# Prologue normalisation order, scratch-slot choice for the K/V/Q splits, and a staged final norm

A Trainium2 kernel in Tile, reviewed for correctness before it was run.

## The reference

~~~python
import jax, jax.numpy as jnp
from jax import lax
import numpy as np
D_MODEL = 1024
BATCH = 1
SEQ = 1024
DEPTH = 1
DEC_BATCH = 1
DEC_SEQ = 32
PAST_LEN = 512
CHUNK = 64
WINDOW = 128
N_HEADS = 8
N_KV_HEADS = 2
HEAD_DIM = 64
ATT_W = N_HEADS * HEAD_DIM
KV_W = N_KV_HEADS * HEAD_DIM
CONV_W = 512
CONV_K = 3
X_HEADS = 4
X_HEAD_DIM = 128
X_W = X_HEADS * X_HEAD_DIM
N_MEM = 256
N_BRANCH = 3
EPS = 1e-6
SPLIT_SIZES = (ATT_W, KV_W, KV_W, ATT_W, CONV_W, CONV_W, CONV_W, CONV_W, X_W, X_W, N_BRANCH * D_MODEL)
IN_W = sum(SPLIT_SIZES)
SPLIT_POINTS = tuple(int(p) for p in np.cumsum(SPLIT_SIZES)[:-1])
kernel_name = 'hybrid_swa_sink_shortconv_memxattn_stream_step'
def rmsnorm(x, g):
    x32 = x.astype(jnp.float32)
    y = x32 * lax.rsqrt(jnp.mean(x32 * x32, axis=-1, keepdims=True) + EPS)
    return (y * g.astype(jnp.float32)).astype(x.dtype)
def alibi_slopes(n):
    return jnp.power(2.0, -8.0 * jnp.arange(1, n + 1, dtype=jnp.float32) / n)
def band_attention(q, kb, vb, qpos, kpos, valid, sink):
    B, N, Q, H, D = q.shape
    G = H // N_KV_HEADS
    qg = q.reshape(B, N, Q, N_KV_HEADS, G, D)
    s = jnp.einsum('bnqkgd,bnskd->bnkgqs', qg, kb).astype(jnp.float32) * (D ** -0.5)
    dist = jnp.abs(qpos[:, :, None] - kpos[:, None, :]).astype(jnp.float32)
    slope = alibi_slopes(H).reshape(N_KV_HEADS, G)[None, None, :, :, None, None]
    s = s - slope * dist[None, :, None, None, :, :]
    s = jnp.where(valid[None, :, None, None, None, :], s, -jnp.inf)
    sink_b = sink.astype(jnp.float32).reshape(N_KV_HEADS, G)[None, None, :, :, None, None]
    m = jnp.maximum(jnp.max(s, axis=-1, keepdims=True), sink_b)
    p = jnp.exp(s - m)
    p = p / (jnp.sum(p, axis=-1, keepdims=True) + jnp.exp(sink_b - m))
    o = jnp.einsum('bnkgqs,bnskd->bnqkgd', p.astype(vb.dtype), vb)
    return o.reshape(B, N, Q, H * D)
def prompt_window_attention(q, k, v, sink):
    B, S = q.shape[:2]
    nc = S // CHUNK
    lb = WINDOW // CHUNK
    pad = ((0, 0), (WINDOW, 0), (0, 0), (0, 0))
    kp = jnp.pad(k, pad).reshape(B, nc + lb, CHUNK, N_KV_HEADS, HEAD_DIM)
    vp = jnp.pad(v, pad).reshape(B, nc + lb, CHUNK, N_KV_HEADS, HEAD_DIM)
    kb = jnp.concatenate([kp[:, j:j + nc] for j in range(lb + 1)], axis=2)
    vb = jnp.concatenate([vp[:, j:j + nc] for j in range(lb + 1)], axis=2)
    qb = q.reshape(B, nc, CHUNK, N_HEADS, HEAD_DIM)
    c0 = jnp.arange(nc)[:, None] * CHUNK
    qpos = c0 + jnp.arange(CHUNK)[None, :]
    kpos = c0 - WINDOW + jnp.arange((lb + 1) * CHUNK)[None, :]
    o = band_attention(qb, kb, vb, qpos, kpos, kpos >= 0, sink)
    return o.reshape(B, S, ATT_W)
def sample_window_attention(q, k, v, ck, cv, sink):
    B, T = q.shape[:2]
    W = ck.shape[1]
    kb = jnp.concatenate([ck, k], axis=1)[:, None]
    vb = jnp.concatenate([cv, v], axis=1)[:, None]
    qpos = (PAST_LEN + jnp.arange(T))[None, :]
    kpos = (PAST_LEN - W + jnp.arange(W + T))[None, :]
    valid = jnp.ones((1, W + T), dtype=bool)
    o = band_attention(q[:, None], kb, vb, qpos, kpos, valid, sink)
    return o.reshape(B, T, ATT_W)
def conv3(up, w, b):
    T = up.shape[1] - (CONV_K - 1)
    return sum(up[:, j:j + T] * w[j] for j in range(CONV_K)) + b
def memory_kv(mem, g, wk, wv):
    B, M = mem.shape[:2]
    mn = rmsnorm(mem, g)
    mk = (mn @ wk).reshape(B, M, X_HEADS, X_HEAD_DIM)
    mv = (mn @ wv).reshape(B, M, X_HEADS, X_HEAD_DIM)
    return mk, mv
def cross_attention(q, mk, mv):
    B, T = q.shape[:2]
    s = jnp.einsum('bthd,bmhd->bhtm', q, mk).astype(jnp.float32) * (X_HEAD_DIM ** -0.5)
    p = jax.nn.softmax(s, axis=-1).astype(mv.dtype)
    return jnp.einsum('bhtm,bmhd->bthd', p, mv).reshape(B, T, X_W)
def split_inputs(x, g, w):
    return jnp.split(rmsnorm(x, g) @ w, SPLIT_POINTS, axis=-1)
def merge_branches(attn, ga, conv, bb, gb, xattn, gx, mg, w_pa, w_pb, w_px, w_out):
    ya = (attn * jax.nn.silu(ga)) @ w_pa
    yb = (bb * conv * jax.nn.silu(gb)) @ w_pb
    yx = (xattn * jax.nn.silu(gx)) @ w_px
    sa, sb, sx = jnp.split(jax.nn.sigmoid(mg), N_BRANCH, axis=-1)
    return (sa * ya + sb * yb + sx * yx) @ w_out
def setup_inputs(seed: int = 0) -> dict:
    key = jax.random.key(seed)
    ks = jax.random.split(key, 24)
    f32 = jnp.float32
    win = min(WINDOW, PAST_LEN)
    nrm = lambda k, shape, s: (jax.random.normal(k, shape, f32) * s).astype(f32)
    return {
        'x_prompt': nrm(ks[0], (BATCH, SEQ, D_MODEL), 1.0),
        'x_sample': nrm(ks[1], (DEC_BATCH, DEC_SEQ, D_MODEL), 1.0),
        'cache_attn_k': nrm(ks[2], (DEPTH, DEC_BATCH, win, N_KV_HEADS, HEAD_DIM), 1.0),
        'cache_attn_v': nrm(ks[3], (DEPTH, DEC_BATCH, win, N_KV_HEADS, HEAD_DIM), 1.0),
        'cache_conv': nrm(ks[4], (DEPTH, DEC_BATCH, CONV_K - 1, CONV_W), 1.0),
        'cache_mem_k': nrm(ks[5], (DEPTH, DEC_BATCH, N_MEM, X_HEADS, X_HEAD_DIM), 1.0),
        'cache_mem_v': nrm(ks[6], (DEPTH, DEC_BATCH, N_MEM, X_HEADS, X_HEAD_DIM), 1.0),
        'mem_prompt': nrm(ks[7], (BATCH, N_MEM, D_MODEL), 1.0),
        'norm_g': 1.0 + nrm(ks[8], (DEPTH, D_MODEL), 0.02),
        'w_in': nrm(ks[9], (DEPTH, D_MODEL, IN_W), D_MODEL ** -0.5),
        'attn_sink': nrm(ks[10], (DEPTH, N_HEADS), 0.5),
        'w_pa': nrm(ks[11], (DEPTH, ATT_W, D_MODEL), ATT_W ** -0.5),
        'conv_w': nrm(ks[12], (DEPTH, CONV_K, CONV_W), CONV_K ** -0.5),
        'conv_b': nrm(ks[13], (DEPTH, CONV_W), 0.01),
        'w_pb': nrm(ks[14], (DEPTH, CONV_W, D_MODEL), CONV_W ** -0.5),
        'mem_norm_g': 1.0 + nrm(ks[15], (DEPTH, D_MODEL), 0.02),
        'w_mk': nrm(ks[16], (DEPTH, D_MODEL, X_W), D_MODEL ** -0.5),
        'w_mv': nrm(ks[17], (DEPTH, D_MODEL, X_W), D_MODEL ** -0.5),
        'w_px': nrm(ks[18], (DEPTH, X_W, D_MODEL), X_W ** -0.5),
        'w_out': nrm(ks[19], (DEPTH, D_MODEL, D_MODEL), D_MODEL ** -0.5),
        'final_g': 1.0 + nrm(ks[20], (D_MODEL,), 0.02),
    }
def reference(x_prompt, x_sample, cache_attn_k, cache_attn_v, cache_conv, cache_mem_k, cache_mem_v,
              mem_prompt, norm_g, w_in, attn_sink, w_pa, conv_w, conv_b, w_pb, mem_norm_g,
              w_mk, w_mv, w_px, w_out, final_g):
    xp = x_prompt
    xs = x_sample
    Bp, S = xp.shape[:2]
    Bs, T = xs.shape[:2]
    win_p = min(WINDOW, S)
    pk, pv, pc, pmk, pmv = [], [], [], [], []
    sk, sv, sc = [], [], []
    for l in range(DEPTH):
        q, k, v, ga, bb, cc, hh, gb, xq, gx, mg = split_inputs(xp, norm_g[l], w_in[l])
        q = q.reshape(Bp, S, N_HEADS, HEAD_DIM)
        k = k.reshape(Bp, S, N_KV_HEADS, HEAD_DIM)
        v = v.reshape(Bp, S, N_KV_HEADS, HEAD_DIM)
        attn = prompt_window_attention(q, k, v, attn_sink[l])
        up = jnp.pad(cc * hh, ((0, 0), (CONV_K - 1, 0), (0, 0)))
        conv = conv3(up, conv_w[l], conv_b[l])
        mk, mv = memory_kv(mem_prompt, mem_norm_g[l], w_mk[l], w_mv[l])
        xattn = cross_attention(xq.reshape(Bp, S, X_HEADS, X_HEAD_DIM), mk, mv)
        xp = xp + merge_branches(attn, ga, conv, bb, gb, xattn, gx, mg, w_pa[l], w_pb[l], w_px[l], w_out[l])
        pk.append(k[:, S - win_p:])
        pv.append(v[:, S - win_p:])
        pc.append(up[:, up.shape[1] - (CONV_K - 1):])
        pmk.append(mk)
        pmv.append(mv)
        q, k, v, ga, bb, cc, hh, gb, xq, gx, mg = split_inputs(xs, norm_g[l], w_in[l])
        q = q.reshape(Bs, T, N_HEADS, HEAD_DIM)
        k = k.reshape(Bs, T, N_KV_HEADS, HEAD_DIM)
        v = v.reshape(Bs, T, N_KV_HEADS, HEAD_DIM)
        attn = sample_window_attention(q, k, v, cache_attn_k[l], cache_attn_v[l], attn_sink[l])
        up = jnp.concatenate([cache_conv[l].astype(cc.dtype), cc * hh], axis=1)
        conv = conv3(up, conv_w[l], conv_b[l])
        xattn = cross_attention(xq.reshape(Bs, T, X_HEADS, X_HEAD_DIM), cache_mem_k[l], cache_mem_v[l])
        xs = xs + merge_branches(attn, ga, conv, bb, gb, xattn, gx, mg, w_pa[l], w_pb[l], w_px[l], w_out[l])
        sk.append(k)
        sv.append(v)
        sc.append(up[:, up.shape[1] - (CONV_K - 1):])
    y_prompt = rmsnorm(xp, final_g)
    y_sample = rmsnorm(xs, final_g)
    return (y_prompt, y_sample,
            jnp.stack(pk), jnp.stack(pv), jnp.stack(pc), jnp.stack(pmk), jnp.stack(pmv),
            jnp.stack(sk), jnp.stack(sv), jnp.stack(sc))
_drawn_inputs = setup_inputs
def setup_inputs(seed=0):
    import zlib
    import numpy as np
    out = dict(_drawn_inputs(seed))
    spreads = {}
    factors = {'attn_sink': 8.0,
     'conv_b': 8.0,
     'mem_norm_g': 8.174,
     'final_g': 8.72,
     'cache_attn_k': 2.996}
    for name, (base, spread) in spreads.items():
        noise = np.random.default_rng([zlib.crc32(name.encode()), seed]).standard_normal(out[name].shape)
        drawn = base * np.exp(spread * noise) if base else spread * noise
        out[name] = __import__('jax').numpy.asarray(drawn.astype(out[name].dtype))
    for name, factor in factors.items():
        out[name] = (out[name] * factor).astype(out[name].dtype)
    return out
~~~

## The kernel before

This version passed the check below.

Parts that the change does not touch are left out, as marked.

~~~python
import numpy as np
import concourse.bass as bass
import concourse.tile as tile
from concourse import mybir
F32 = mybir.dt.float32
F32R = mybir.dt.float32r
AF = mybir.ActivationFunctionType
ALU = mybir.AluOpType
AX = mybir.AxisListType
PSUM = bass.MemoryType.PSUM
DRAM = bass.MemoryType.DRAM
D = 1024
NP = 1024
NS = 32
NT = NP + NS
H = 264
CH = 352
NCH = 3
EPS = 1e-6
BIG = 1e30
XS = 128.0 ** -0.5
T_K, T_V, T_Q, T_GA, T_XQ, T_GX = 0, 1, 2, 6, 10, 14
T_CC, T_HH, T_BB, T_GB, T_MG = 18, 22, 26, 30, 34
C_G, C_MG, C_HALF, C_ONE, C_NSL, C_FG, C_IDENT, C_W = 0, 8, 16, 17, 18, 20, 28, 156
B11, T2, B21, T1, T3, B22, T4 = range(7)
def stream_kernel(tc, A, O):
# ... lines 27 to 29 left out
    with ExitStack() as ctx:
        sb = ctx.enter_context(tc.tile_pool(name="sb", bufs=1))
        sm = ctx.enter_context(tc.tile_pool(name="sm", bufs=2))
        dr = ctx.enter_context(tc.tile_pool(name="dr", bufs=1, space=DRAM))
        pp = ctx.enter_context(tc.tile_pool(name="pp", bufs=1, space=PSUM))
        pq = ctx.enter_context(tc.tile_pool(name="pq", bufs=4, space=PSUM))
# ... lines 36 to 38 left out
        def dram(name, shape, dt=F32):
            return dr.tile(shape, dt, name=name, tag=name)
# ... lines 41 to 46 left out
        def half(tag, name, dt=F32, bufs=2, shape=(128, 528)):
            return sb.tile(list(shape), dt, name=name, tag=tag, bufs=bufs)
# ... lines 49 to 51 left out
        def bank2(name, i=None):
            if i is None:
                i = turns[0] = 1 - turns[0]
            return pp.tile([128, 2, 512], F32, name=name, tag=f"P{i}")
        def bank(name, shape=(128, 512)):
            return pq.tile(list(shape), F32, name=name, tag="Q")
        def xslot(i, name, dt=F32, n=NT):
            return sb.tile([128, n], dt, name=name, tag=f"X{i}")
        cst = sb.tile([128, C_W], F32, name="cst")
# ... lines 61 to 70 left out
        def sub_lo(eng, lo, x, hi):
            eng.tensor_tensor(out=lo, in0=x, in1=hi.bitcast(F32), op=ALU.subtract)
        def mm3(out, lh, ll, rh, rl, first, last, free=False):
            pe.matmul(out, lh, rh, start=first, stop=False, skip_group_check=free)
            pe.matmul(out, lh, rl, start=False, stop=False, skip_group_check=free)
            pe.matmul(out, ll, rh, start=False, stop=last, skip_group_check=free)
        def raw_load(src, name, width=512):
            r = sb.tile([128, width], F32, name=name, tag="raw", bufs=5)
# ... lines 79 to 81 left out
        def w_pair(src, name, eng=None):
            n = src.shape[1]
            hi = sb.tile([128, n], F32R, name=f"wh{name}", tag="whi", bufs=4)
            lo = sb.tile([128, n], F32R, name=f"wl{name}", tag="wlo", bufs=4)
# ... lines 86 to 88 left out
        class Weights:
# ... lines 90 to 94 left out
            def comb(self, i, a, b, op):
                s = sb.tile([128, 512], F32, name=f"S{i}_{self.nm}", tag="S", bufs=3)
# ... lines 97 to 128 left out
        XA = [[[None, None] for _ in range(7)] for _ in range(2)]
        def quad(t, s, cs):
            if len(cs) == 2:
                return t[:, s * 528:(s + 1) * 528].rearrange("p (c h) -> p c h", c=2)
            return t[:, s * H:(s + 1) * H]
        def pv(ps, cs):
            return ps[:, :, :H] if len(cs) == 2 else ps[:, 0, :H]
        def flat(t, cs):
            return t[:, 0:528].rearrange("p (c h) -> p c h", c=2) if len(cs) == 2 else t[:, 0:H]
        def product(ps, cs, j, w, first, last):
            for i, c in enumerate(cs):
                for k in range(4):
# ... lines 141 to 153 left out
        gn = [0]
        def group(nm, cs, out_tile, c11, done):
            st = {}
            gn[0] += 1
            one_ = gn[0] % 2
            turns[0] = one_
            def acc(nm_, i):
                if len(cs) == 1 and nm_ in ("pa", "pc"):
                    return bank(f"{nm_}{nm}", (128, 1, 512))
                return bank2(f"{nm_}{nm}", i)
            def total(tile, s, ps, first):
                q = quad(st[tile], s, cs)
                dve.tensor_tensor(out=q, in0=pv(ps, cs), in1=flat(st["u2"], cs) if first else q, op=ALU.add)
            def s0():
                st["a"], st["b"] = out_tile(0), out_tile(1)
                st["pa"] = acc("pa", one_)
                product(st["pa"], cs, B11, pair(), True, True)
                st["u2"] = half("u2", f"u2{nm}")
                act.copy(flat(st["u2"], cs), pv(st["pa"], cs))
            def s1():
                p = acc("pb", 1 - one_)
                product(p, cs, T2, pair(), True, True)
                u = flat(st["u2"], cs)
                dve.tensor_tensor(out=u, in0=pv(p, cs), in1=u, op=ALU.add)
            def s2():
                product(st["pa"], cs, B21, pair(), False, True)
                c11(quad(st["a"], 0, cs), pv(st["pa"], cs))
            def s3():
                st["pc"] = acc("pc", 1 - one_)
                product(st["pc"], cs, T1, pair(), True, True)
                total("b", 1, st["pc"], True)
            def s4():
                st["pd"] = acc("pd", one_)
                product(st["pd"], cs, T3, pair(), True, True)
                total("b", 1, st["pd"], False)
            def s5():
                product(st["pc"], cs, B22, pair(), False, True)
                total("a", 1, st["pc"], True)
                done(0, st["a"])
            def s6():
                product(st["pd"], cs, T4, pair(), False, True)
                total("b", 0, st["pd"], True)
                done(1, st["b"])
            return [s0, s1, s2, s3, s4, s5, s6]
        def o_tile(nm):
            return lambda i: sb.tile([128, NT], F32, name=f"o{nm}_{i}", tag="O", bufs=4)
        def in_pieces(fa, fb):
            return [A["w_in"][x] for x in (2 * fa, 2 * fb, 2 * fb + 1, 2 * fa + 1)]
        c0, c1, both = (0,), (1,), (0, 1)
        def tanh_half(out, x):
            act.activation(out, x, AF.Tanh, scale=0.5)
        def one_plus(out, t, x):
            dve.scalar_tensor_tensor(out=out, in0=t, scalar=1.0, in1=x, op0=ALU.add, op1=ALU.mult)
        def split_out(dst, x, scale, nm, n):
            hi = half("pth", f"eh{nm}", F32R)[:, :n]
            lo = half("ptl", f"el{nm}", F32R)[:, :n]
            act.activation(hi, x, AF.Copy, scale=scale)
            dve.scalar_tensor_tensor(out=lo, in0=x, scalar=scale, in1=hi.bitcast(F32), op0=ALU.mult, op1=ALU.subtract)
            move(out=dst(0), in_=hi)
            move(out=dst(1), in_=lo)
        def q_group(nm, t, dst, scale):
            def done(i, o):
                for s in range(2):
                    sl = slice(s * 528, (s + 1) * 528)
                    split_out(lambda l: dst[t + i, l][:, sl], o[:, sl], scale, f"{nm}{i}{s}", 528)
            return group(nm, both, o_tile(nm), act.copy, done)
        def gate_group(nm, t, dst):
            def done(i, o):
                for s in range(2):
                    x = o[:, s * 528:(s + 1) * 528]
                    g = s2_tile(f"g{nm}{i}{s}")
                    tanh_half(g, x)
                    one_plus(x, g, x)
                move(out=dst[t + i], in_=o)
            return group(nm, both, o_tile(nm), act.copy, done)
        CV = {}
        def conv_in_group(f):
            def tap(acc, n, dst, src):
                dve.scalar_tensor_tensor(out=acc[:, dst], in0=src, scalar=cw[:, f, n:n + 1], in1=acc[:, dst],
                                         op0=ALU.mult, op1=ALU.add)
            def taps(u, acc):
                for a, b in ((0, NP), (NP, NT)):
                    for n, d in ((1, 1), (0, 2)):
                        tap(acc, n, slice(a + d, b), u[:, a:b - d])
                tap(acc, 0, slice(NP, NP + 2), cw[:, f, 4:6])
                tap(acc, 1, slice(NP, NP + 1), cw[:, f, 5:6])
            def done(i, o):
                if i == 0:
                    CV["cc"] = o
                    return
                u, acc = CV["cc"], o
                dve.tensor_tensor(out=u, in0=u, in1=o, op=ALU.mult)
                pool.tensor_copy(nco[:, f, 0:2], u[:, NP - 2:NP])
                pool.tensor_copy(nco[:, f, 2:4], u[:, NT - 2:NT])
                CV["acc"] = acc
                defer(1, lambda: act.activation(acc, u, AF.Identity, scale=cw[:, f, 2:3], bias=cw[:, f, 3:4]))
                defer(2, lambda: taps(u, acc))
            return group(f"ch{f}", both, o_tile(f"ch{f}"), act.copy, done)
        def conv_out_group(f):
            def done(i, o):
                acc = CV["acc"]
                if i == 0:
                    pool.tensor_tensor(out=acc, in0=acc, in1=o, op=ALU.mult)
                    return
                for s in range(2):
                    sl = slice(s * 528, (s + 1) * 528)
                    g = s2_tile(f"gb{f}{s}")
                    tanh_half(g, o[:, sl])
                    one_plus(o[:, sl], g, o[:, sl])
                    pool.tensor_tensor(out=o[:, sl], in0=o[:, sl], in1=acc[:, sl], op=ALU.mult)
                move(out=BOd[f], in_=o)
            return group(f"bg{f}", both, o_tile(f"bg{f}"), act.copy, done)
        def mg_group(nm, t):
            def done(i, o):
                x = o[:, 528:] if i == 0 else o
                tanh_half(x, x)
                move(out=MGd[t + i], in_=o)
            return group(nm, both, o_tile(nm), tanh_half, done)
        def q_direct(nm, t):
            for i in range(2):
                w = [w_pair(raw_load(A["w_in"][2 * (T_Q + t + i) + h], f"r{nm}{i}{h}"), f"{nm}{i}{h}", dve)
                     for h in range(2)]
                for c in range(2):
                    ps = bank2(f"pd{nm}{c}{i}")
                    for s in range(2):
                        for kh in range(2):
                            hi, lo = w[kh]
                            for k in range(4):
                                kc = slice(k * 128, (k + 1) * 128)
                                xh, xl = (x[k] for x in XD[c, kh, s])
                                mm3(ps[:, s, :H], hi[:, kc], lo[:, kc], xh, xl, kh + k == 0, kh == 1 and k == 3)
                    hi, lo = (half(tag, f"{tag}{nm}{c}{i}", F32R).rearrange("p (s h) -> p s h", s=2)
                              for tag in ("pth", "ptl"))
                    act.activation(hi, ps[:, :, :H], AF.Copy, scale=0.125)
                    dve.scalar_tensor_tensor(out=lo, in0=ps[:, :, :H], scalar=0.125, in1=hi.bitcast(F32), op0=ALU.mult,
                                             op1=ALU.subtract)
                    for l, x in enumerate((hi, lo)):
                        move(out=Qd[t + i, l].rearrange("p (s c h) -> p s c h", s=2, c=2)[:, :, c], in_=x)
                    yield
        def kv_group(nm, f2):
            w = [w_pair(raw_load(A["w_in"][2 * f + h], f"rkv{f}{h}"), f"kv{f}{h}", dve) for f in f2 for h in range(2)]
            o = [o_tile(nm)(i) for i in range(2)]
            for c in range(2):
                for i in range(2):
                    ps = bank2(f"pd{nm}{c}{i}")
                    for s in range(2):
                        for kh in range(2):
                            hi, lo = w[2 * i + kh]
                            for k in range(4):
                                kc = slice(k * 128, (k + 1) * 128)
                                xh, xl = (x[k] for x in XD[c, kh, s])
                                mm3(ps[:, s, :H], hi[:, kc], lo[:, kc], xh, xl, kh + k == 0, kh == 1 and k == 3)
                    act.copy(o[i].rearrange("p (s c h) -> p s c h", s=2, c=2)[:, :, c], ps[:, :, :H])
                if c == 0:
                    yield
            yield
            move(out=O["attn_k"], in_=o[0][:, 896:1056])
            move(out=O["attn_v"], in_=o[1][:, 896:1056])
            for s in range(2):
                sl = slice(s * 528, (s + 1) * 528)
                split_out(lambda l: Kd[l][:, sl], o[0][:, sl], 1.0, f"{nm}{s}", 528)
                yield
            for j in range(3):
                tiles = [4 * j + i for i in range(4)] if j < 2 else [8]
                n, m = (128, 4) if j < 2 else (NS, 1)
                ps = bank(f"vt{j}").rearrange("p (a b) -> p a b", a=4)
                for i, tt in enumerate(tiles):
                    pe.transpose(ps[:n, i, :], o[1][:, tt * 128:tt * 128 + n], ident)
                hi = half("pth", f"vh{j}", F32R)[:, :512].rearrange("p (a b) -> p a b", a=4)
                lo = half("ptl", f"vl{j}", F32R)[:, :512].rearrange("p (a b) -> p a b", a=4)
                act.copy(hi[:n, :m], ps[:n, :m])
                sub_lo(dve, lo[:n, :m], ps[:n, :m], hi[:n, :m])
                for l, x in enumerate((hi, lo)):
                    move(out=Vd[tiles[0]:tiles[0] + m, :n, l].rearrange("a p d -> p a d"), in_=x[:n, :m])
                yield
        def column_rstd(parts, cols, w, nm):
            ps = bank(f"cs{nm}")
            for j in range(cols):
                for i, a in enumerate(parts):
                    pe.matmul(ps[:w, 2 * j:2 * j + 2], a[:, j * w:(j + 1) * w], one.broadcast_to([128, 2]),
                              start=i == 0, stop=i == len(parts) - 1)
            va = sm.tile([128, 6], F32, name=f"va{nm}", tag="va")
            pv_ = ps[:w, :2 * cols].rearrange("p (j t) -> p j t", t=2)
            dve.tensor_scalar(out=va[:w, :cols].unsqueeze(2), in0=pv_[:, :, 0:1], scalar1=1.0 / D, scalar2=EPS,
                              op0=ALU.mult, op1=ALU.add)
            rs = sm.tile([128, 6], F32, name=f"rs{nm}", tag="rs", bufs=3)
            pool.tensor_tensor(out=rs[:w, :cols], in0=va[:w, :cols], in1=nhalf[:w].broadcast_to([w, cols]), op=ALU.pow)
            return rs
        def spread(out, rs, j, w):
            pe.matmul(out, rs[:w, j:j + 1].broadcast_to([w, 128]), ident[:w, :w], start=True, stop=True)
        def r_chunk(parts, nm):
            rs = column_rstd(parts, 6, 88, nm)
            ps = bank2(f"rp{nm}")
            for j in range(6):
                spread(ps[:, j // 3, (j % 3) * 88:(j % 3 + 1) * 88], rs, j, 88)
            r = half("u2", f"R{nm}")
            act.copy(r.rearrange("p (s h) -> p s h", s=2), ps[:, :, :H])
            return r
        def slot(c, j, l):
            return 14 * c + 2 * j + l
        XR = {}
        def x_load(c, kp, tag):
            t = xslot(tag, f"xr{c}_{kp}")
            move(out=t, in_=A["xT"][c, kp])
            XR.setdefault(c, []).append(t)
        def xk(c, k):
            return XR[c][k // 2][:, (k % 2) * 528:(k % 2 + 1) * 528]
        def x_squares(c):
            tot = None
            for k in range(8):
                s = half("gt", f"sq{c}_{k}", F32, 3)
                act.activation(s, xk(c, k), AF.Square)
                if tot is None:
                    tot = s
                else:
                    dve.tensor_tensor(out=tot, in0=tot, in1=s, op=ALU.add)
            return tot
# ... lines 371 to 381 left out
        XD = {}
# ... lines 383 to 386 left out
        def x_blocks(c, b12):
            ops = {}
            for kh, s, j in ((0, 0, B11), (0, 1, None), (1, 0, B21), (1, 1, B22)):
                ops[kh, s] = op = operand(c, j, b12 if j is None else None)
                XD[c, kh, s] = [[t[:, k * H:(k + 1) * H] for k in range(4)] for t in op]
            for kh in range(2):
# ... lines 393 to 395 left out
        def x_sums(c):
# ... lines 397 to 414 left out
            for kk in range(2):
                put(t4, kk, u[kk])
        MT, MS, mps = [], {}, {}
        def mem_load(i):
            t = half(("qh", "kw", "vw", "ao")[i], f"memt{i}")[:, :512]
            move(out=t, in_=A["memT"][:, i * 512:(i + 1) * 512])
            MT.append(t)
        def mem_scale(i):
            s = s2_tile(f"msq{i}")[:, :512]
            act.activation(s, MT[i], AF.Square)
            if i == 0:
                MS["acc"] = s
            else:
                dve.tensor_tensor(out=MS["acc"], in0=MS["acc"], in1=s, op=ALU.add)
            for k in range(2):
                v = MT[i][:, k * 256:(k + 1) * 256]
                g = cst[:, C_MG + 2 * i + k:C_MG + 2 * i + k + 1]
                act.activation(v, v, AF.Copy, scale=g)
        def mt(k):
            return MT[k // 2][:, (k % 2) * 256:(k % 2 + 1) * 256]
        def mv_step(k, w):
            if k == 0:
                for m in range(2):
                    mps[m] = bank(f"mvp{m}")
            for m in range(2):
                pe.matmul(mps[m], mt(k)[:, m * 128:(m + 1) * 128], w, start=k == 0, stop=k == 7)
        def mem_w(src, name, tag, bufs):
            t = sb.tile([128, 528 if tag in ("qh", "kw", "vw", "ao") else 512], F32, name=name, tag=tag, bufs=bufs)[:, :512]
            move(out=t, in_=src)
            return t
        def mem_rstd():
            MS["rs"] = rs = column_rstd([MS["acc"][:, :256], MS["acc"][:, 256:]], 2, 128, "m")
            ps = bank("rpm")
            for m in range(2):
                spread(ps[:, m * 128:(m + 1) * 128], rs, m, 128)
            MS["rm"] = rm = s2_tile("rm")[:, :256]
            act.copy(rm, ps[:, :256])
        def mv_out():
            for m in range(2):
                mo = s2_tile(f"mvo{m}")[:, :512]
                act.activation(mo, mps[m], AF.Copy, scale=MS["rs"][:, m:m + 1])
                move(out=O["mem_v"][m], in_=mo)
                hi = half("pth", f"mvh{m}", F32R)[:, :512]
                lo = half("ptl", f"mvl{m}", F32R)[:, :512]
                act.copy(hi, mo)
                sub_lo(dve, lo, mo, hi)
                for l, x in enumerate((hi, lo)):
                    move(out=MVd[:, :, m, l].rearrange("h p d -> p h d"),
                         in_=x.rearrange("p (h d) -> p h d", h=4))
        def mk_step(f):
            w = wmk[2 * f:2 * f + 2]
            if f % 2 == 0:
                mps["k", f // 2] = bank(f"mkp{f}")
            ps = mps["k", f // 2][:, (f % 2) * 256:(f % 2 + 1) * 256]
            for k in range(8):
                cs = slice((k % 4) * 128, (k % 4 + 1) * 128)
                pe.matmul(ps, w[k // 4][:, cs], mt(k), start=k == 0, stop=k == 7, skip_group_check=True)
        def mk_out():
            for g in range(2):
                mo = s2_tile(f"mko{g}")[:, :512]
                mv_, rm = mo.rearrange("p (f n) -> p f n", f=2), MS["rm"].unsqueeze(1).broadcast_to([128, 2, 256])
                dve.tensor_tensor(out=mv_, in0=mps["k", g].rearrange("p (f n) -> p f n", f=2), in1=rm, op=ALU.mult)
                move(out=O["mem_k"][2 * g:2 * g + 2].rearrange("f p n -> p f n"), in_=mv_)
                hi = half("pth", f"mkh{g}", F32R)[:, :512]
                lo = half("ptl", f"mkl{g}", F32R)[:, :512]
                act.copy(hi, mo)
                sub_lo(dve, lo, mo, hi)
                for l, x in enumerate((hi, lo)):
                    move(out=MKd[2 * g:2 * g + 2, :, l].rearrange("f p n -> p f n"),
                         in_=x.rearrange("p (f n) -> p f n", f=2))
        def softmax(s2v, src, n, w, cols, nmx, scale, den):
            for j in range(cols):
                act.activation(s2v[:n, j, :w], src[:n, j, :w], AF.Exp, bias=nmx[:n, j:j + 1], scale=scale,
                               accum_out=den[:n, j:j + 1])
        def normalise(s2v, n, w, cols, rd):
            for j in range(cols):
                act.activation(s2v[:n, j, :w], s2v[:n, j, :w], AF.Copy, scale=rd[:n, j:j + 1])
        def split_pt(ps, nm, n, p=128):
            h = half("pth", f"pth{nm}", F32R)
            l = half("ptl", f"ptl{nm}", F32R)
            act.copy(h[:p, n], ps[:p, n])
            sub_lo(dve, l[:p, n], ps[:p, n], h[:p, n])
# ... lines 497 to 499 left out
        def sink_norm(s2v, n, w, nm):
            mx = sm.tile([128, 4], F32, name=f"mx{nm}", tag="mx", bufs=3)
            dve.tensor_reduce(out=mx[:n, :2], in_=s2v[:n, :2, :w + 1], axis=AX.X, op=ALU.max, negate=True)
            den = sm.tile([128, 4], F32, name=f"den{nm}", tag="den", bufs=3)
            softmax(s2v, s2v, n, w + 1, 2, mx, 1.0, den)
            rd = sm.tile([128, 4], F32, name=f"rd{nm}", tag="rd", bufs=3)
            dve.reciprocal(rd[:n, :2], den[:n, :2])
            normalise(s2v, n, w, 2, rd)
        def cross_softmax(Sv, s2v, n, cols, nm):
            mx = sm.tile([128, 4], F32, name=f"mx{nm}", tag="mx", bufs=3)
            dve.tensor_reduce(out=mx[:n, :cols], in_=Sv[:n, :cols], axis=AX.X, op=ALU.max, negate=True)
            dve.tensor_scalar(out=mx[:n, :cols], in0=mx[:n, :cols], scalar1=XS, scalar2=None, op0=ALU.mult)
            den = sm.tile([128, 4], F32, name=f"den{nm}", tag="den", bufs=3)
            softmax(s2v, Sv, n, 256, cols, mx, XS, den)
            rd = sm.tile([128, 4], F32, name=f"rd{nm}", tag="rd", bufs=3)
            dve.reciprocal(rd[:n, :cols], den[:n, :cols])
            normalise(s2v, n, 256, cols, rd)
        C = {}
        KV, QT = {}, {}
        class Window:
# ... lines 520 to 540 left out
            def scores(self):
# ... lines 542 to 545 left out
                S = [bank(f"S{nm}_{kv}") for kv in range(2)]
# ... lines 547 to 577 left out
        class WindowSample:
# ... lines 579 to 597 left out
            def scores(self):
                S = [bank(f"Ss{kv}") for kv in range(2)]
# ... lines 600 to 631 left out
        MKV = {}
        class Cross:
# ... lines 634 to 649 left out
            def scores(self):
                mk = MKV[self.h][0]
                S = bank(f"S{self.nm}").rearrange("p (c j) -> p c j", c=2)
# ... lines 653 to 672 left out
        class CrossSample:
            def __init__(self, g):
                self.g, self.nm = g, f"xs{g}"
            def load(self):
# ... lines 677 to 679 left out
                for l in range(2):
                    move(out=self.q[:, l], in_=XQd[hs, l, :, ts].rearrange("h p n -> p h n"))
                self.gx = half("gt", f"g{self.nm}", F32, 3)[:, :256][:, :64].rearrange("p (h n) -> p h n", h=2)
                move(out=self.gx, in_=GXd[hs, :, ts].rearrange("h p n -> p h n"))
                self.ao = half("ao", f"xo{self.nm}")[:, :64].rearrange("p (h n) -> p h n", h=2)
# ... lines 685 to 694 left out
            def scores(self):
                S = bank(f"S{self.nm}").rearrange("p (c j) -> p c j", c=2)
                for h in range(2):
                    c = slice(h * 256, (h + 1) * 256)
                    mm3(S[:NS, h], self.q[:, 0, h], self.q[:, 1, h], self.mk[0][:, c], self.mk[1][:, c], True, True)
                self.s2 = s2_tile(f"s{self.nm}")[:, :512].rearrange("p (c j) -> p c j", c=2)
                cross_softmax(S, self.s2, NS, 2, self.nm)
            def turn(self):
                ps = bank(f"pt{self.nm}")
                for m in range(2):
                    for h in range(2):
                        c = (m * 2 + h) * NS
                        pe.transpose(ps[:, c:c + NS], self.s2[:NS, h, m * 128:(m + 1) * 128], ident[:NS, :NS])
                self.p = split_pt(ps, self.nm, slice(0, 4 * NS))
            def out(self):
                o = bank(f"o{self.nm}")[:, :64].rearrange("p (h n) -> p h n", h=2)
                for m in range(2):
                    for a, b in ((0, 0), (0, 1), (1, 0)):
                        for h in range(2):
                            cs = slice((m * 2 + h) * NS, (m * 2 + h + 1) * NS)
                            hs = slice(m * 256 + h * 128, m * 256 + (h + 1) * 128)
                            pe.matmul(o[:, h], self.mv[a][:, hs], self.p[b][:, cs],
                                      start=(m == 0 and a + b == 0 and h == 0), stop=(m == 1 and a == 1 and h == 1))
                dve.tensor_tensor(out=self.ao, in0=o, in1=self.gx, op=ALU.mult)
                move(out=XOd[2 * self.g:2 * self.g + 2, :, NP:NT].rearrange("h p n -> p h n"), in_=self.ao)
        G = []
# ... lines 721 to 724 left out
        cw = sb.tile([128, 4, 6], F32, name="cw")
        nco = sb.tile([128, 4, 4], F32, name="nco")
        add("q2", T_Q + 2, T_Q + 3, q_group("q2", 2, Qd, 0.125))
        for t in (0, 2):
            add(f"ga{t}", T_GA + t, T_GA + t + 1, gate_group(f"ga{t}", t, GAd))
        n_first = len(G)
        for t in (0, 2):
            add(f"xq{t}", T_XQ + t, T_XQ + t + 1, q_group(f"x{t}", t, XQd, 1.0))
        for t in (0, 2):
            add(f"gx{t}", T_GX + t, T_GX + t + 1, gate_group(f"gx{t}", t, GXd))
        for f in range(4):
            add(f"ch{f}", T_CC + f, T_HH + f, conv_in_group(f))
            add(f"bg{f}", T_BB + f, T_GB + f, conv_out_group(f))
        for t in range(0, 24, 2):
            add(f"mg{t}", T_MG + t, T_MG + t + 1, mg_group(f"mg{t}", t))
        move(out=cst, in_=A["consts"])
        wmv = []
        for i in range(4):
            mem_load(i)
            for k in (2 * i, 2 * i + 1):
                wmv.append(mem_w(A["w_mv"][k], f"rmv{k}", ("whi", "wlo")[k // 4], 4))
                if 0 < k < 5:
                    x_load(0, k - 1, slot(1, (T1, T2)[(k - 1) // 2], (k - 1) % 2))
        for k in range(4):
            x_load(1, k, slot(1, (T4, T3)[k // 2], k % 2))
        wmk = [mem_w(A["w_mk"][k], f"rmk{k}", *(("S", 3), ("qh", 2), ("kw", 2), ("vw", 2), ("ao", 2), ("raw", 5))[max(k - 2, 0)])
               for k in range(8)]
        for i in range(4):
            mem_scale(i)
            for k in (2 * i, 2 * i + 1):
                mv_step(k, wmv[k])
        sq = [x_squares(c) for c in range(2)]
        R0 = r_chunk([sq[0]], "x0")
        mk_step(0)
        x_norm(0, R0)
        mem_rstd()
        mk_step(1)
        R1 = r_chunk([sq[1]], "x1")
        x_blocks(0, [xslot(slot(0, T4, l), f"b12{l}", F32R) for l in range(2)])
        kv = kv_group("kv", (T_K, T_V))
        mk_step(2)
        mk_step(3)
        x_norm(1, R1)
        mk_out()
        next(kv)
        mv_out()
        x_blocks(1, [sb.tile([128, NT], F32R, name=f"b12c1{l}", tag="O", bufs=4) for l in range(2)])
        next(kv)
        x_sums(0)
        qd = q_direct("q0", 0)
        next(qd)
        x_sums(1)
        for _ in range(3):
            next(qd)
            next(kv, None)
        C["dist"] = sb.tile([128, 256], F32, name="dist")
        move(out=C["dist"], in_=A["dists"][:, :256])
        sk = sb.tile([128, 10], F32, name="sk")
        move(out=sk, in_=A["sinks"])
        move(out=cw, in_=A["convc"])
        C["skp"], C["sks"] = sk[:, 0:8].rearrange("p (t k) -> p t k", t=4), sk[:, 8:10]
        for i in range(n_first):
            for n, st in enumerate(G[i]):
                step(st)
                if i == 0:
                    next(kv, None)
        win = [Window(b, t) for b in range(8) for t in range(4)]
        units = win + [WindowSample()] + [Cross(h, u) for h in range(4) for u in range(4)] + [CrossSample(0), CrossSample(1)]
# ... lines 793 to 795 left out
        end = events[-1][0] + 1
        for i, st in enumerate(steps):
            step(st)
            while events and events[0][0] * (len(steps) - 8) <= i * end:
# ... lines 800 to 802 left out
        SRC = AOd, BOd, XOd
        BR = {(0, 0): (0, 1, 14, 15), (0, 2): (2, 3, 16, 17), (0, 1): (4, 5, 18, 19),
              (1, 0): (8, 9, 22, 23), (1, 2): (10, 11, 24, 25), (1, 1): (12, 13, 26, 27)}
        ZX = 6, 7, 20, 21
        RAW = "qh", "kw", "vw", "ao", "pth", "ptl"
        def branch(c, br):
            t = [[xslot(BR[c, br][2 * l + kp], f"br{c}{br}{l}{kp}", F32R) for kp in range(2)] for l in range(2)]
            for k in range(4):
# ... lines 811 to 813 left out
                hi, lo = (t[l][k // 2][:, (k % 2) * 528:(k % 2 + 1) * 528] for l in range(2))
                act.activation(hi, r, AF.Copy, scale=0.25)
                dve.scalar_tensor_tensor(out=lo, in0=r, scalar=0.25, in1=hi.bitcast(F32), op0=ALU.mult,
                                         op1=ALU.subtract)
# ... lines 818 to 823 left out
        def piece(i):
            for n in range(i, min(i + 5, len(pieces))):
                if n not in praw:
                    praw[n] = raw_load(pieces[n], f"rp{n}")
                    if n < 48:
                        c, br, f = yseq[n]
                        ysg[n] = sg = half("gt", f"sg{n}", F32, 3) if n % 2 else s2_tile(f"sg{n}")
                        move(out=sg.rearrange("p (s h) -> p s h", s=2),
                             in_=MGd[8 * br + f].rearrange("p (s c h) -> p s c h", s=2, c=2)[:, :, c])
# ... lines 833 to 837 left out
        def z_tile(c, f):
            if (c, f // 2) not in ZS:
                nm = f"z{c}_{f // 2}"
                ZS[c, f // 2] = sb.tile([128, NT], F32, name=nm, tag="O", bufs=4) if c else xslot(ZX[f // 2], nm)
# ... lines 842 to 850 left out
        def y_tile(i, bt):
            c, br, f = yseq[i]
            wh, wl = piece(i)
            ps = bank2(f"y{i}")
            for s in range(2):
                for k in range(4):
# ... lines 857 to 861 left out
            if br == 0:
                one_plus(zv, sv, pv_)
            else:
                one_plus(pv_, sv, pv_)
                dve.tensor_tensor(out=zv, in0=pv_, in1=zv, op=ALU.add)
# ... lines 867 to 870 left out
        ahead = {0: (0, 2), 6: (0, 1), 14: (1, 0), 22: (1, 2), 30: (1, 1)}
        for i, (c, br, f) in enumerate(yseq):
            if i in ahead:
                bt[ahead[i]] = branch(*ahead[i])
            y_tile(i, bt[c, br])
        RT, SQ = {}, {}
# ... lines 877 to 882 left out
        def out_tile(n):
            c, s, f = oseq[n]
            w = [piece(48 + 2 * n + h) for h in range(2)]
            ss = range(2) if s is None else (s,)
            ps = bank2(f"wo{n}") if s is None else bank(f"wo{n}", (128, 1, 512))
            for i, s_ in enumerate(ss):
                for k in range(8):
                    kc = slice((k % 4) * 128, (k % 4 + 1) * 128)
                    ts = slice((k % 2) * 528 + s_ * H, (k % 2) * 528 + (s_ + 1) * H)
                    zh, zl = (t[:, ts] for t in ZO[c, k // 2])
                    mm3(ps[:, i, :H], w[k // 4][0][:, kc], w[k // 4][1][:, kc], zh, zl, k == 0, k == 7)
            sl = slice(ss[0] * H, (ss[-1] + 1) * H)
            r = result(c, f)[:, sl]
            rv = r.rearrange("p (s h) -> p s h", h=H)
            dve.tensor_tensor(out=rv, in0=ps[:, :, :H], in1=rv, op=ALU.add)
            q = s2_tile(f"rsq{n}")[:, :len(ss) * H]
            act.activation(q, r, AF.Square)
            if f:
                dve.tensor_tensor(out=q, in0=q, in1=SQ[c, s], op=ALU.add)
            SQ[c, s] = q
            if f in (0, 2, 4):
                act.activation(r, r, AF.Copy, scale=cst[:, C_FG + f:C_FG + f + 1])
        def finish(c, s):
            nm = f"o{c}{s}"
            q = SQ[0, None][:, s * H:(s + 1) * H] if c == 0 else SQ[c, s]
            rs = column_rstd([q], 3, 88, nm)
            ps = bank(f"rp{nm}")[:, :H]
            for j in range(3):
                spread(ps[:, j * 88:(j + 1) * 88], rs, j, 88)
            R = half("u2", f"R{nm}")[:, :H]
            act.copy(R, ps)
            for g in range(8):
                r = result(c, g)[:, s * H:(s + 1) * H]
                if g in (0, 2, 4):
                    pool.tensor_tensor(out=r, in0=r, in1=R, op=ALU.mult)
                else:
                    dve.scalar_tensor_tensor(out=r, in0=r, scalar=cst[:, C_FG + g:C_FG + g + 1], in1=ps, op0=ALU.mult,
                                             op1=ALU.mult)
                move(out=O["yT"][c, g][:, s * H:(s + 1) * H], in_=r)
        residual(0)
        residual(1)
        for n in range(len(oseq)):
            out_tile(n)
            if n in (9, 10):
                finish(0, n - 9)
            if n == 17:
                finish(1, 0)
        finish(1, 1)
def _tiles(w):
    k, n = w.shape[0] // 128, w.shape[1] // 128
    return w.reshape(k, 128, n, 128).transpose(2, 1, 0, 3)
def _halves(w):
    return _tiles(w).reshape(-1, 128, 2, 512).transpose(0, 2, 1, 3).reshape(-1, 128, 512)
def _w_in(w_in, heads):
    q, k, v, ga, bb, cc, hh, gb, xq, gx, mg = np.split(
        w_in, [512, 640, 768, 1280, 1792, 2304, 2816, 3328, 3840, 4352], axis=1)
    return _halves(np.concatenate([k, v, q[:, heads], ga[:, heads], xq, gx, cc, hh, bb, gb, mg], axis=1))
def _consts(x):
    c = np.zeros((128, C_W), np.float32)
    c[:, C_IDENT:C_IDENT + 128] = np.eye(128)
    for kv in range(2):
        c[:, C_NSL + kv] = -(2.0 ** -(kv * 4 + np.arange(128) // 32 + 1.0))
    c[:, C_HALF] = -0.5
# ... lines 946 to 981 left out
_OUTS = {"yT": (2, 8, 128, 528), "attn_k": (128, 160), "attn_v": (128, 160), "conv": (128, 4, 4),
         "mem_k": (4, 128, 256), "mem_v": (2, 128, 512)}
def kernel(**inputs):
    import concourse.bacc as bacc
    from concourse.bass_utils import run_bass_kernel_spmd
    arrays = _layout({n: np.asarray(v) for n, v in inputs.items()})
    nc = bacc.Bacc("TRN2", target_bir_lowering=False, num_devices=1)
    A = {n: nc.dram_tensor(f"in_{n}", v.shape, mybir.dt.from_np(v.dtype), kind="ExternalInput").ap()
         for n, v in arrays.items()}
    O = {n: nc.dram_tensor(f"out_{n}", s, F32, kind="ExternalOutput").ap() for n, s in _OUTS.items()}
# ... lines 992 to 1005 left out
~~~

## The change

The edit aims to shorten stalls around the RMS-norm chains. The column sums for x and memory now go to the paired PSUM banks and start earlier, with mk matmuls and block building placed between a sum and the broadcast that needs its result. The hi/lo splits of K, V and the c=1 half of the Q that `q_direct` computes move to the idle `s2`, `u2` and `gt` scratch slots, so they do not queue behind `pth`/`ptl`. The final norm becomes a two-stage generator, so output matmuls can run between the statistics and the scaling.

~~~diff
--- before.py
+++ after.py
@@ -203,11 +203,10 @@
         def tanh_half(out, x):
             act.activation(out, x, AF.Tanh, scale=0.5)
         def one_plus(out, t, x):
             dve.scalar_tensor_tensor(out=out, in0=t, scalar=1.0, in1=x, op0=ALU.add, op1=ALU.mult)
-        def split_out(dst, x, scale, nm, n):
-            hi = half("pth", f"eh{nm}", F32R)[:, :n]
-            lo = half("ptl", f"el{nm}", F32R)[:, :n]
+        def split_out(dst, x, scale, nm, n, tags=(("pth", 2), ("ptl", 2))):
+            hi, lo = (half(tag, f"e{l}{nm}", F32R, bufs)[:, :n] for l, (tag, bufs) in enumerate(tags))
             act.activation(hi, x, AF.Copy, scale=scale)
             dve.scalar_tensor_tensor(out=lo, in0=x, scalar=scale, in1=hi.bitcast(F32), op0=ALU.mult, op1=ALU.subtract)
             move(out=dst(0), in_=hi)
             move(out=dst(1), in_=lo)
@@ -281,10 +280,10 @@
                             for k in range(4):
                                 kc = slice(k * 128, (k + 1) * 128)
                                 xh, xl = (x[k] for x in XD[c, kh, s])
                                 mm3(ps[:, s, :H], hi[:, kc], lo[:, kc], xh, xl, kh + k == 0, kh == 1 and k == 3)
-                    hi, lo = (half(tag, f"{tag}{nm}{c}{i}", F32R).rearrange("p (s h) -> p s h", s=2)
-                              for tag in ("pth", "ptl"))
+                    hi, lo = (half(tag, f"q{l}{nm}{c}{i}", F32R, 3 if tag == "gt" else 2).rearrange(
+                        "p (s h) -> p s h", s=2) for l, tag in enumerate(("gt", "gt") if c else ("pth", "ptl")))
                     act.activation(hi, ps[:, :, :H], AF.Copy, scale=0.125)
                     dve.scalar_tensor_tensor(out=lo, in0=ps[:, :, :H], scalar=0.125, in1=hi.bitcast(F32), op0=ALU.mult,
                                              op1=ALU.subtract)
                     for l, x in enumerate((hi, lo)):
@@ -310,25 +309,25 @@
             move(out=O["attn_k"], in_=o[0][:, 896:1056])
             move(out=O["attn_v"], in_=o[1][:, 896:1056])
             for s in range(2):
                 sl = slice(s * 528, (s + 1) * 528)
-                split_out(lambda l: Kd[l][:, sl], o[0][:, sl], 1.0, f"{nm}{s}", 528)
+                split_out(lambda l: Kd[l][:, sl], o[0][:, sl], 1.0, f"{nm}{s}", 528, (("s2", 3), ("u2", 2)))
                 yield
             for j in range(3):
                 tiles = [4 * j + i for i in range(4)] if j < 2 else [8]
                 n, m = (128, 4) if j < 2 else (NS, 1)
                 ps = bank(f"vt{j}").rearrange("p (a b) -> p a b", a=4)
                 for i, tt in enumerate(tiles):
                     pe.transpose(ps[:n, i, :], o[1][:, tt * 128:tt * 128 + n], ident)
-                hi = half("pth", f"vh{j}", F32R)[:, :512].rearrange("p (a b) -> p a b", a=4)
-                lo = half("ptl", f"vl{j}", F32R)[:, :512].rearrange("p (a b) -> p a b", a=4)
+                hi = half("s2", f"vh{j}", F32R, 3)[:, :512].rearrange("p (a b) -> p a b", a=4)
+                lo = half("s2", f"vl{j}", F32R, 3)[:, :512].rearrange("p (a b) -> p a b", a=4)
                 act.copy(hi[:n, :m], ps[:n, :m])
                 sub_lo(dve, lo[:n, :m], ps[:n, :m], hi[:n, :m])
                 for l, x in enumerate((hi, lo)):
                     move(out=Vd[tiles[0]:tiles[0] + m, :n, l].rearrange("a p d -> p a d"), in_=x[:n, :m])
                 yield
-        def column_rstd(parts, cols, w, nm):
-            ps = bank(f"cs{nm}")
+        def column_rstd(parts, cols, w, nm, pair_=False):
+            ps = bank2(f"cs{nm}")[:, 0] if pair_ else bank(f"cs{nm}")
             for j in range(cols):
                 for i, a in enumerate(parts):
                     pe.matmul(ps[:w, 2 * j:2 * j + 2], a[:, j * w:(j + 1) * w], one.broadcast_to([128, 2]),
                               start=i == 0, stop=i == len(parts) - 1)
@@ -340,10 +339,9 @@
             pool.tensor_tensor(out=rs[:w, :cols], in0=va[:w, :cols], in1=nhalf[:w].broadcast_to([w, cols]), op=ALU.pow)
             return rs
         def spread(out, rs, j, w):
             pe.matmul(out, rs[:w, j:j + 1].broadcast_to([w, 128]), ident[:w, :w], start=True, stop=True)
-        def r_chunk(parts, nm):
-            rs = column_rstd(parts, 6, 88, nm)
+        def r_chunk(rs, nm):
             ps = bank2(f"rp{nm}")
             for j in range(6):
                 spread(ps[:, j // 3, (j % 3) * 88:(j % 3 + 1) * 88], rs, j, 88)
             r = half("u2", f"R{nm}")
@@ -441,11 +439,11 @@
         def mem_w(src, name, tag, bufs):
             t = sb.tile([128, 528 if tag in ("qh", "kw", "vw", "ao") else 512], F32, name=name, tag=tag, bufs=bufs)[:, :512]
             move(out=t, in_=src)
             return t
-        def mem_rstd():
-            MS["rs"] = rs = column_rstd([MS["acc"][:, :256], MS["acc"][:, 256:]], 2, 128, "m")
-            ps = bank("rpm")
+        def mem_spread():
+            rs = MS["rs"]
+            ps = bank2("rpm")[:, 0]
             for m in range(2):
                 spread(ps[:, m * 128:(m + 1) * 128], rs, m, 128)
             MS["rm"] = rm = s2_tile("rm")[:, :256]
             act.copy(rm, ps[:, :256])
@@ -738,10 +736,12 @@
         for t in range(0, 24, 2):
             add(f"mg{t}", T_MG + t, T_MG + t + 1, mg_group(f"mg{t}", t))
         move(out=cst, in_=A["consts"])
         wmv = []
+        mem_load(0)
         for i in range(4):
-            mem_load(i)
+            if i < 3:
+                mem_load(i + 1)
             for k in (2 * i, 2 * i + 1):
                 wmv.append(mem_w(A["w_mv"][k], f"rmv{k}", ("whi", "wlo")[k // 4], 4))
                 if 0 < k < 5:
                     x_load(0, k - 1, slot(1, (T1, T2)[(k - 1) // 2], (k - 1) % 2))
@@ -753,19 +753,22 @@
             mem_scale(i)
             for k in (2 * i, 2 * i + 1):
                 mv_step(k, wmv[k])
         sq = [x_squares(c) for c in range(2)]
-        R0 = r_chunk([sq[0]], "x0")
+        r0 = column_rstd([sq[0]], 6, 88, "x0", True)
+        MS["rs"] = column_rstd([MS["acc"][:, :256], MS["acc"][:, 256:]], 2, 128, "m", True)
         mk_step(0)
+        R0 = r_chunk(r0, "x0")
         x_norm(0, R0)
-        mem_rstd()
         mk_step(1)
-        R1 = r_chunk([sq[1]], "x1")
+        r1 = column_rstd([sq[1]], 6, 88, "x1", True)
         x_blocks(0, [xslot(slot(0, T4, l), f"b12{l}", F32R) for l in range(2)])
         kv = kv_group("kv", (T_K, T_V))
         mk_step(2)
         mk_step(3)
+        R1 = r_chunk(r1, "x1")
         x_norm(1, R1)
+        mem_spread()
         mk_out()
         next(kv)
         mv_out()
         x_blocks(1, [sb.tile([128, NT], F32R, name=f"b12c1{l}", tag="O", bufs=4) for l in range(2)])
@@ -905,8 +908,9 @@
         def finish(c, s):
             nm = f"o{c}{s}"
             q = SQ[0, None][:, s * H:(s + 1) * H] if c == 0 else SQ[c, s]
             rs = column_rstd([q], 3, 88, nm)
+            yield
             ps = bank(f"rp{nm}")[:, :H]
             for j in range(3):
                 spread(ps[:, j * 88:(j + 1) * 88], rs, j, 88)
             R = half("u2", f"R{nm}")[:, :H]
@@ -918,17 +922,21 @@
                 else:
                     dve.scalar_tensor_tensor(out=r, in0=r, scalar=cst[:, C_FG + g:C_FG + g + 1], in1=ps, op0=ALU.mult,
                                              op1=ALU.mult)
                 move(out=O["yT"][c, g][:, s * H:(s + 1) * H], in_=r)
+            yield
         residual(0)
         residual(1)
         for n in range(len(oseq)):
             out_tile(n)
-            if n in (9, 10):
-                finish(0, n - 9)
-            if n == 17:
-                finish(1, 0)
-        finish(1, 1)
+            if n in (9, 17):
+                fin = [finish(n // 16, s) for s in range(2 - n // 16)]
+            if n in (9, 11, 17, 18):
+                for x in fin:
+                    next(x)
+        fin = finish(1, 1)
+        next(fin)
+        next(fin)
 def _tiles(w):
     k, n = w.shape[0] // 128, w.shape[1] // 128
     return w.reshape(k, 128, n, 128).transpose(2, 1, 0, 3)
 def _halves(w):
~~~

## The check

The check is the build for the chip, then a run in the instruction-level simulator with its race detector on. The run must end, and the outputs must be finite and agree with the reference within bounds. The ways it can end:

A. it passes
B. a data race: two accesses to the same memory (SBUF, PSUM or DRAM) that nothing orders, a PSUM bank conflict among them
C. a semaphore race: a wait that different increments can meet, or an increment or clear that is not ordered with a wait and can change what the wait sees
D. deadlock or hang: instructions wait on each other for ever, whether the build finds the cycle, the simulator stops, or the run times out
E. NaN or inf turns up in an output or on the way
F. wrong values: finite, but they differ from the reference by more than the check allows
G. a read of memory that was never written or still holds another tile's data, or an access out of bounds
H. the build refuses the kernel: no space, an operand or instruction that the hardware rules do not allow, or a check of the builder such as low-precision accumulation
I. the chip stops the program with an error

## The review, before the run

The arithmetic is unchanged. The risk lies in slot lifetimes, PSUM tags, generator counts and build-time tile arguments.

**PSUM tag Q (4 bufs).** `mvp0` and `mvp1` are live from `mv_step` to `mv_out`. `mk_step(0)` adds `mkp0` and `mk_step(2)` adds `mkp2`, which makes exactly four. The prologue `column_rstd` calls and `rpm` no longer use Q, so nothing needs a fifth. `mk_out` and `mv_out` free all four before `vt0` asks for one.

**PSUM tags P0/P1 (1 buf each).** The order is csx0, csm, rpx0, csx1, rpx1, rpm, then the kv banks, alternating through `turns`. Each tile is drained by the DVE `tensor_scalar` or `act.copy` in the same function, before its tag comes round again. `kv = kv_group(...)` only creates a generator and takes no bank until `next(kv)`. Groups pass explicit indices to `bank2`, so a shifted starting parity is harmless.

**PSUM bits.** In `column_rstd` each column pair closes its group before the next `start`, and `[:, 0]` keeps the output in one bank. Clearing bits leaves the earlier columns' data, as before.

**`rs` (3 bufs).** The live tiles are r0 until `r_chunk(r0)`, `MS["rs"]` until `mv_out`, and r1 until `r_chunk(r1)`. At most three are held even if r0 lingers. In the tail, two finishers hold two.

**`gt` (3 bufs).** sq[0] and sq[1] are last read by the x0 and x1 column sums, both well before `q_direct`. The c=1 pair takes two slots; the i=1 pair waits only on its predecessor's subtract and DMAs.

**`s2`.** `MS["acc"]` dies at csm, earlier than before. `rm` is now allocated immediately before `mk_out`, so rm, mko0 and mko1 are the peak at three. eh/vh/vl tiles are transient and released by their stores.

**`u2` (2 bufs).** R0 and R1 are consumed by `x_norm` before the kv splits. Group u2 tiles begin only in `G[0]`, after both splits. The two R tiles at n=11 fit two slots.

The allocations counted above are feasible in program order, so they leave Tile a non-deadlocking schedule, and Tile orders every reuse.

**Generators.** kv gets 2 + 3 + 7 calls as before; the splits are calls 3 and 4, and vt0 to vt2 are 5 to 7. `finish` yields twice, and every instance gets exactly two `next` calls, so no StopIteration. `range(2 - n // 16)` gives two finishers at n=9 and one at n=17. The tail handles (1,1).

**Tail data.** `finish(0, *)` reads `SQ[0, None]` at n=9, where the first finisher already read it. At n=9, rsq7, rsq8 and rsq9 make three s2 tiles, and both readers now run before rsq10. Previously rsq7 lived until n=10. Results for both chunks are set up by `residual(0)` and `residual(1)` before the loop, so scaling at n=11 delays no earlier allocation. The two rp banks plus an output bank fit Q.

**Loads.** `mem_load(i + 1)` only changes issue order. `MT` is still appended 0 to 3, and each of its tags already has two buffers.

**Dtypes and shapes.** F32R in slots also used as F32 already occurs in `whi`/`wlo`. All new splits are at most 528 wide, and the DMA views are unchanged. New names such as `q0q000` and `e0kv0` do not collide in the shown code.

**Numerics.** Same operands, same engines, same rounding. Delaying R1 or rm changes no input, because `x_blocks(0)` uses only chunk 0.

**Least trusted place:** `half("s2", ..., F32R, 3)`. The definition of `s2_tile` is not shown, so its buffer count cannot be matched directly. The y prefetch asks for three even-numbered `sg` tiles in `s2` at once, which agrees with the literal 3. A mismatch would be a build matter.

Chances: A 93%, B 1%, C 0.5%, D 2%, E 0.5%, F 1%, G 0.5%, H 1%, I 0.5%.

Forecast: A.

## The result

The version passed the check. It also gave the right result on a Trainium2 chip.

## An earlier try

An earlier version of this change deadlocked:

~~~text
DeadlockException: Deadlock detected!
Tile rpm_358 (needed by I-359, InstMatmult from kernel.py::342) is waiting for a slot of tag 'Q' of pool 'pq' (bufs=4); all of that tag's slots are held by mkp0_255, mkp2_324, mvp0_156, mvp1_157.
Tile xh0_6_679 (needed by I-681, InstTensorCopy from kernel.py::383) is waiting for a slot of tag 'X12' of pool 'sb' (bufs=1); all of that tag's slots are held by b120_300.
Tile S4_q2_1137 (needed by I-1138, InstTensorTensor from kernel.py::97) is waiting for a slot of tag 'S' of pool 'sb' (bufs=3); all of that tag's slots are held by S1_q2_1010, S2_q2_1012, S3_q2_1105.
Tile pdq001_863 (needed by I-864, InstMatmult from kernel.py::74) is waiting for a slot of tag 'P0' of pool 'pp' (bufs=1); all of that tag's slots are held by pdq000_697.
Tile rga0_3_1028 (needed by I-1029, InstDMACopy from kernel.py::38) is waiting for a slot of tag 'raw' of pool 'sb' (bufs=5); all of that tag's slots are held by rga0_0_1022, rga0_1_1024, rga0_2_1026, rq2_2_1002, rq2_3_1004.
[cut]
~~~

From that version to this one:

~~~diff
--- before.py
+++ after.py
@@ -319,20 +319,20 @@
                 for i, tt in enumerate(tiles):
                     pe.transpose(ps[:n, i, :], o[1][:, tt * 128:tt * 128 + n], ident)
                 hi = half("s2", f"vh{j}", F32R, 3)[:, :512].rearrange("p (a b) -> p a b", a=4)
                 lo = half("s2", f"vl{j}", F32R, 3)[:, :512].rearrange("p (a b) -> p a b", a=4)
                 act.copy(hi[:n, :m], ps[:n, :m])
                 sub_lo(dve, lo[:n, :m], ps[:n, :m], hi[:n, :m])
                 for l, x in enumerate((hi, lo)):
                     move(out=Vd[tiles[0]:tiles[0] + m, :n, l].rearrange("a p d -> p a d"), in_=x[:n, :m])
                 yield
-        def column_rstd(parts, cols, w, nm):
-            ps = bank(f"cs{nm}")
+        def column_rstd(parts, cols, w, nm, pair_=False):
+            ps = bank2(f"cs{nm}")[:, 0] if pair_ else bank(f"cs{nm}")
             for j in range(cols):
                 for i, a in enumerate(parts):
                     pe.matmul(ps[:w, 2 * j:2 * j + 2], a[:, j * w:(j + 1) * w], one.broadcast_to([128, 2]),
                               start=i == 0, stop=i == len(parts) - 1)
             va = sm.tile([128, 6], F32, name=f"va{nm}", tag="va")
             pv_ = ps[:w, :2 * cols].rearrange("p (j t) -> p j t", t=2)
             dve.tensor_scalar(out=va[:w, :cols].unsqueeze(2), in0=pv_[:, :, 0:1], scalar1=1.0 / D, scalar2=EPS,
                               op0=ALU.mult, op1=ALU.add)
             rs = sm.tile([128, 6], F32, name=f"rs{nm}", tag="rs", bufs=3)
@@ -436,19 +436,19 @@
                     mps[m] = bank(f"mvp{m}")
             for m in range(2):
                 pe.matmul(mps[m], mt(k)[:, m * 128:(m + 1) * 128], w, start=k == 0, stop=k == 7)
         def mem_w(src, name, tag, bufs):
             t = sb.tile([128, 528 if tag in ("qh", "kw", "vw", "ao") else 512], F32, name=name, tag=tag, bufs=bufs)[:, :512]
             move(out=t, in_=src)
             return t
         def mem_spread():
             rs = MS["rs"]
-            ps = bank("rpm")
+            ps = bank2("rpm")[:, 0]
             for m in range(2):
                 spread(ps[:, m * 128:(m + 1) * 128], rs, m, 128)
             MS["rm"] = rm = s2_tile("rm")[:, :256]
             act.copy(rm, ps[:, :256])
         def mv_out():
             for m in range(2):
                 mo = s2_tile(f"mvo{m}")[:, :512]
                 act.activation(mo, mps[m], AF.Copy, scale=MS["rs"][:, m:m + 1])
                 move(out=O["mem_v"][m], in_=mo)
@@ -748,25 +748,25 @@
         for k in range(4):
             x_load(1, k, slot(1, (T4, T3)[k // 2], k % 2))
         wmk = [mem_w(A["w_mk"][k], f"rmk{k}", *(("S", 3), ("qh", 2), ("kw", 2), ("vw", 2), ("ao", 2), ("raw", 5))[max(k - 2, 0)])
                for k in range(8)]
         for i in range(4):
             mem_scale(i)
             for k in (2 * i, 2 * i + 1):
                 mv_step(k, wmv[k])
         sq = [x_squares(c) for c in range(2)]
-        r0 = column_rstd([sq[0]], 6, 88, "x0")
-        MS["rs"] = column_rstd([MS["acc"][:, :256], MS["acc"][:, 256:]], 2, 128, "m")
+        r0 = column_rstd([sq[0]], 6, 88, "x0", True)
+        MS["rs"] = column_rstd([MS["acc"][:, :256], MS["acc"][:, 256:]], 2, 128, "m", True)
         mk_step(0)
         R0 = r_chunk(r0, "x0")
         x_norm(0, R0)
         mk_step(1)
-        r1 = column_rstd([sq[1]], 6, 88, "x1")
+        r1 = column_rstd([sq[1]], 6, 88, "x1", True)
         x_blocks(0, [xslot(slot(0, T4, l), f"b12{l}", F32R) for l in range(2)])
         kv = kv_group("kv", (T_K, T_V))
         mk_step(2)
         mk_step(3)
         R1 = r_chunk(r1, "x1")
         x_norm(1, R1)
         mem_spread()
         mk_out()
         next(kv)
~~~

## Which parts matter

Each of these was run through the same check:

- the change without its part at lines 314 to 323 (from `split_out(lambda l: Kd[l][:, sl], o[0][:, sl], 1.0, f"{nm}{s}", 528)`) of the kernel before: passed the check

## Why

**PSUM tag `Q`, four slots.** This place has no spare slot, and the earlier try deadlocked on it.

In code order, `mv_step(0, ...)` first writes `mvp0` and `mvp1`, `mk_step(0)` writes `mkp0`, and `mk_step(2)` writes `mkp2`. That fills `bufs=4`. `mem_spread()` comes after that, then `mk_out()` and `mv_out()`, which read those four tiles.

In the earlier try `mem_spread` said `ps = bank("rpm")`, a fifth `Q` tile. The message names it: "Tile rpm_358 ... is waiting for a slot of tag 'Q'", with the slots held by `mkp0`, `mkp2`, `mvp0`, `mvp1`. The waiter stands after the holders' writes and before their reads. The reads of `mkp0` and `mkp2` in `mk_out` also need `MS["rm"]`, which `act.copy(rm, ps[:, :256])` fills from `rpm`. That closes the cycle.

`mvp0` and `mvp1` need only `MS["rs"]`. Their reader writes an `s2_tile`, first written after `rm` and `mko0`. If `s2_tile` uses tag `s2` (its definition is left out), tag order held it back too.

The `pdq001` line fits as a consequence. `pdq000` is read into a `pth` tile, and `mk_out`'s `mkh` tiles come earlier in that tag.

The before-version was safe by order: `mem_rstd()` and the x1 `r_chunk` ran before `mk_step(2)`, so their banks took the fourth slot in turn. The change moves the broadcast past `mk_step(2)` and must therefore leave `Q`: `ps = bank2("rpm")[:, 0]`. By count, the three prologue column sums fitted in `Q`, since at most three tiles were held when each asked. Moving `rpm` alone was not run.

**Tags `P0` and `P1`, one slot each.** The prologue now writes csx0, csm, rpx0, csx1, rpx1 and rpm, on alternating tags. Each is drained by the `tensor_scalar` in `column_rstd` or by an `act.copy`, and neither needs a later tile of the same tag. Before the change there were two such toggles, now six, so the K/V banks start on the same tag as before.

**PSUM contents.** In `column_rstd` each column pair finishes before the next `start=i == 0`. The PSUM page says that such a start clears status bits over the bank but keeps the data, so earlier columns survive. The two `mk_step` calls that share a bank also stay one after the other.

**Scratch slots.** The K/V splits in `s2` and `u2` are released once their subtract and stores are done. Without the part at lines 314 to 323 the kernel also passes, so that choice does not carry correctness. For `gt`, `sq[0]` and `sq[1]` are last read by the column sums, before `q_direct`. Its four tiles share three slots, and in the code shown the fourth waits for the first pair's subtract and stores.

**Generators.** `kv` still gives its splits on calls 3 and 4 and its transposes on calls 5 to 7. The `finish(0, s)` pair is advanced at n = 9 and 11, `finish(1, 0)` at 17 and 18, and the last instance twice after the loop. The `yield` that closes `finish` is needed: without it the second plain `next` would raise `StopIteration` while the kernel is traced (not run).

**Numbers.** Operands and rounding are the same. Both column sums of chunk 0 now read `SQ[0, None]` at n = 9, after that chunk's last square; `oseq` itself is left out.

The evidence does not show whether the `gt` move or the staged tail would pass or matter alone, nor any gain in time.

## On a chip

The version also gave the right result on a Trainium2 chip, so the simulator pass is confirmed there for what was run. Nothing shown says whether the new order is faster, which is left to a timed run.

## The review in hindsight

The forecast was right, and the step that decided it was the first: counting `mvp0`, `mvp1`, `mkp0` and `mkp2` as exactly four `Q` tiles, and noting that "the prologue `column_rstd` calls and `rpm` no longer use Q, so nothing needs a fifth". The earlier try fails at that fifth tile, with those four holders.

Two small points. "A shifted starting parity is harmless" is a worry that a count removes: two prologue toggles before and six after leave the parity as it was. The statement that rsq7, rsq8 and rsq9 make three `s2` tiles at n = 9 rests on `oseq` and `s2_tile`, which are left out, so it was an inference stated as a count.

The sentence that ends the slot counts, that allocations feasible in program order give Tile a schedule without deadlock, names the thing to check. It could have added why a fifth tile would be fatal here: the readers of `mkp0` and `mkp2` need `rm`, which comes out of that very tile, and those of `mvp0` and `mvp1` write scratch tiles that come after `rm` in the code.

## What to carry to other kernels

When a change moves a broadcast or reduction later to hide latency, recount every tag at the new position: list the tiles already written and not yet read for the last time. If the moved tile would be one more than `bufs`, and the holders are freed only by work that needs its result or that tag order puts behind such work, the build deadlocks, as the earlier try did. One remedy is to move the temporary to a tag whose tiles are drained without waiting for it, as here; recount that tag too. Read the other lines of a deadlock message as possible consequences, and look first for the waiter whose holders are read later in the code by work that needs its result or that tag order puts behind such work.
